# A change to a kernel

A Trainium2 kernel in raw Bass. Each change is traced through the code before it is run; then its result is given, and at the end why.

## The inputs

From the reference program:

~~~python
D_MODEL = 2048
BATCH = 1
SEQ = 256
DEPTH = 1
N_META = 16
SSM_WIDTH = D_MODEL // 2
SSM_GROUP = 16
SSM_GROUPS = SSM_WIDTH // SSM_GROUP
SSM_STATE = 64
DT_MIN = 1e-3
DT_MAX = 1e-1
HEAD_DIM = 128
N_HEADS = (D_MODEL // 2) // HEAD_DIM
N_KV_HEADS = 2
ATTN_WIDTH = N_HEADS * HEAD_DIM
KV_WIDTH = N_KV_HEADS * HEAD_DIM
WINDOW = 128
BLOCK = 128
N_BRANCH = 2
IN_COLS = SSM_WIDTH + ATTN_WIDTH + 2 * KV_WIDTH + N_BRANCH * D_MODEL
PEER_HEADS = 8
PEER_KEYS = 128
PEER_N_EXPERTS = PEER_KEYS * PEER_KEYS
PEER_QDIM = 256
PEER_TOPK = 16
PEER_TOKEN_BLOCK = 256
NORM_EPS = 1e-6
NEG_INF = -1e30
kernel_name = "hybrid_s5_swa_peer_encoder"
_drawn_inputs = setup_inputs
def setup_inputs(seed: int = 0) -> dict:
    key = jax.random.key(seed)
    ks = jax.random.split(key, 28)
    f32 = jnp.float32
    def nrm(k, shape, scale):
        return jax.random.normal(k, shape, f32) * scale
    G, P, C = SSM_GROUPS, SSM_STATE, SSM_GROUP
    n = jnp.arange(P, dtype=f32)
    return {
        "x": nrm(ks[0], (BATCH, SEQ, D_MODEL), 1.0),
        "meta_tokens": nrm(ks[1], (N_META, D_MODEL), 1.0),
        "norm_mix": 1.0 + nrm(ks[2], (DEPTH, D_MODEL), 0.05),
        "w_in": nrm(ks[3], (DEPTH, D_MODEL, IN_COLS), D_MODEL ** -0.5),
        "b_gate": nrm(ks[4], (DEPTH, N_BRANCH * D_MODEL), 0.02),
        "ssm_lam_re": -0.5 + nrm(ks[5], (DEPTH, 2, G, P), 0.01),
        "ssm_lam_im": math.pi * n + nrm(ks[6], (DEPTH, 2, G, P), 0.01),
        "ssm_log_dt": jax.random.uniform(ks[7], (DEPTH, 2, G), f32, math.log(DT_MIN), math.log(DT_MAX)),
        "ssm_b_re": nrm(ks[8], (DEPTH, 2, G, P, C), (2.0 * C) ** -0.5),
        "ssm_b_im": nrm(ks[9], (DEPTH, 2, G, P, C), (2.0 * C) ** -0.5),
        "ssm_c_re": nrm(ks[10], (DEPTH, 2, G, C, P), 0.5),
        "ssm_c_im": nrm(ks[11], (DEPTH, 2, G, C, P), 0.5),
        "ssm_d": nrm(ks[12], (DEPTH, SSM_WIDTH), 1.0),
        "ssm_w_glu": nrm(ks[13], (DEPTH, SSM_WIDTH, SSM_WIDTH), SSM_WIDTH ** -0.5),
        "ssm_b_glu": nrm(ks[14], (DEPTH, SSM_WIDTH), 0.02),
        "attn_sink": nrm(ks[15], (DEPTH, N_HEADS), 1.0),
        "w_proj_ssm": nrm(ks[16], (DEPTH, SSM_WIDTH, D_MODEL), SSM_WIDTH ** -0.5),
        "w_proj_attn": nrm(ks[17], (DEPTH, ATTN_WIDTH, D_MODEL), ATTN_WIDTH ** -0.5),
        "w_out": nrm(ks[18], (DEPTH, D_MODEL, D_MODEL), D_MODEL ** -0.5),
        "norm_ffn": 1.0 + nrm(ks[19], (DEPTH, D_MODEL), 0.05),
        "peer_w_q": nrm(ks[20], (DEPTH, D_MODEL, PEER_HEADS * PEER_QDIM), D_MODEL ** -0.5),
        "peer_k1": nrm(ks[21], (DEPTH, PEER_HEADS, PEER_KEYS, PEER_QDIM // 2), (PEER_QDIM // 2) ** -0.5),
        "peer_k2": nrm(ks[22], (DEPTH, PEER_HEADS, PEER_KEYS, PEER_QDIM // 2), (PEER_QDIM // 2) ** -0.5),
        "peer_u": nrm(ks[23], (DEPTH, PEER_N_EXPERTS, D_MODEL), D_MODEL ** -0.5),
        "peer_v": nrm(ks[24], (DEPTH, PEER_N_EXPERTS, D_MODEL), 0.5),
        "norm_final": 1.0 + nrm(ks[25], (D_MODEL,), 0.05),
    }
def setup_inputs(seed=0):
    import zlib
    import numpy as np
    out = dict(_drawn_inputs(seed))
    spreads = {}
    factors = {'b_gate': 5.237, 'ssm_lam_re': 6.799, 'ssm_b_glu': 5.101, 'attn_sink': 5.299}
    for name, (base, spread) in spreads.items():
        noise = np.random.default_rng([zlib.crc32(name.encode()), seed]).standard_normal(out[name].shape)
        drawn = base * np.exp(spread * noise) if base else spread * noise
        out[name] = __import__('jax').numpy.asarray(drawn.astype(out[name].dtype))
    for name, factor in factors.items():
        out[name] = (out[name] * factor).astype(out[name].dtype)
    return out
~~~

## The kernel

This version passes the check below. Parts that the changes do not touch are left out, as marked.

~~~python
from contextlib import ExitStack
import concourse.bass as bass
from concourse import mybir
import numpy as np
F32 = mybir.dt.float32
F32R = mybir.dt.float32r
BF16 = mybir.dt.bfloat16
U32 = mybir.dt.uint32
ALU = mybir.AluOpType
ACT = mybir.ActivationFunctionType
AX_X = mybir.AxisListType.X
P = 128
# ... lines 13 to 24 left out
PH, NK, TOPK = 8, 128, 16
# ... lines 26 to 48 left out
PAIRS = TT * PH // 2
PICKS = 2 * TOPK
# ... lines 51 to 55 left out
def build(nc, W, keys, par, bw, cw, meta, x, gffn, gfin, u_tab, v_tab, out):
    top = ExitStack()
    with top:
# ... lines 59 to 150 left out
        keyt = sbt(exp_, "keyt", [P, PH, 2, NK])
# ... lines 152 to 161 left out
        e2f = sbt(exp_, "e2f", [P, TT, PH * TOPK])
# ... lines 163 to 176 left out
        e1f = sbt(exp_, "e1f", [P, TT, PH * TOPK])
# ... lines 178 to 182 left out
        sct = sbt(exp_, "sct", [P, TT * PH, 2 * NK])
        exp_.close()
        acts = [late[:, 2 * ZW:2 * ZW + SEG * SEQ].rearrange("p (i t) -> p i t", i=SEG),
                hs2[:, 0, :].rearrange("p (i t) -> p i t", i=SEG),
                keyt[:, :, :, :].rearrange("p h s n -> p h (s n)"),
                sct[:, 0:PH, :]]
# ... lines 189 to 194 left out
        sct1 = sct[:, PH:2 * PH, :].rearrange("p h n -> p (h n)")
# ... lines 196 to 237 left out
        s_hf = sem("s_hf")
        s_uk = sem("s_uk")
        s_vp, s_ve = sem("s_vp"), sem("s_ve")
        s_qT = [sem("s_qT0"), sem("s_qT1")]
        s_sc, s_lg, s_nm, s_pe, s_pn, s_pt, s_pT, s_av, s_yb = (
            sem(n) for n in ("s_sc", "s_lg", "s_nm", "s_pe", "s_pn", "s_pt", "s_pT", "s_av", "s_yb"))
        s_al = sem("s_al")
        s_bw = sem("s_bw")
        s_cw = [sem("s_cw0"), sem("s_cw1")]
        s_scur, s_cpl = sem("s_scur"), sem("s_cpl")
        s_inH, s_inL = sem("s_inH"), sem("s_inL")
        s_cp = sem("s_cp")
        s_bt, s_bs, s_at = sem("s_bt"), sem("s_bs"), sem("s_at")
        s_acur, s_am, s_abm = sem("s_acur"), sem("s_am"), sem("s_abm")
        s_kb, s_kbs, s_eye = sem("s_kb"), sem("s_kbs"), sem("s_eye")
        s_bu = sem("s_bu")
        s_tb, s_abs, s_trg = sem("s_tb"), sem("s_abs"), sem("s_trg")
        s_ang = sem("s_ang")
        s_ab = sem("s_ab")
        s_gin = sem("s_gin")
        s_gst = sem("s_gst")
        s_oc, s_os = sem("s_oc"), sem("s_os")
        s_re = sem("s_re")
        s_y = sem("s_y")
        s_ye = sem("s_ye")
        s_gs = sem("s_gs")
        s_gc = [sem(f"s_gc{q}") for q in range(4)]
        s_gn = sem("s_gn")
        s_ga = [sem(f"s_ga{q}") for q in range(4)]
        s_gh = sem("s_gh")
        s_gp = [sem(f"s_gp{q}") for q in range(RING)]
        s_gel, s_sgg, s_glu, s_sig, s_ya = sem("s_gel"), sem("s_sgg"), sem("s_glu"), sem("s_sig"), sem("s_ya")
        s_ybh, s_ybl = sem("s_ybh"), sem("s_ybl")
        s_pm, s_msum = sem("s_pm"), sem("s_msum")
        s_mh, s_mT = sem("s_mh"), sem("s_mT")
        s_hs = sem("s_hs")
        s_key, s_gfd, s_gbd = sem("s_key"), sem("s_gfd"), sem("s_gbd")
        s_nf = sem("s_nf")
        s_sq2, s_ms2, s_rt2, s_t2, s_h2T = (
            sem(n) for n in ("s_sq2", "s_ms2", "s_rt2", "s_t2", "s_h2T"))
        s_fp, s_fq = sem("s_fp"), sem("s_fq")
        s_pq, s_front, s_rows = sem("s_pq"), sem("s_front"), sem("s_rows")
        s_third = sem("s_third")
        s_qp = sem("s_qp")
        s_ps, s_psc = sem("s_ps"), sem("s_psc")
        s_tk, s_gm, s_gex, s_eid = sem("s_tk"), sem("s_gm"), sem("s_gex"), sem("s_eid")
        s_u = [sem(f"s_u{i}") for i in range(UV)]
        s_vv = [sem(f"s_vv{i}") for i in range(UV)]
        s_dot = sem("s_dot")
        s_gl = sem("s_gl")
        s_eT, s_wp, s_wT, s_z, s_zero = sem("s_eT"), sem("s_wp"), sem("s_wT"), sem("s_z"), sem("s_zero")
        s_ex = sem("s_ex")
        s_sums, s_tot = sem("s_sums"), sem("s_tot")
        s_fsq, s_frt, s_fin, s_out = (sem(n) for n in ("s_fsq", "s_frt", "s_fin", "s_out"))
        s_fcp = sem("s_fcp")
        s_dt, s_du, s_dm, s_da, s_ar, s_ag = (sem(n) for n in ("s_dt", "s_du", "s_dm", "s_da", "s_ar", "s_ag"))
        s_oh, s_g, s_aw, s_dvd = (sem(n) for n in ("s_oh", "s_g", "s_aw", "s_dvd"))
        LAG = 2
        PICKS_FROM = 8
        FIRST_HALVES = ((), ((2, 0), (2, 1)), ((3, 0),), ((3, 1),), ((4, 0),), ((4, 1),), ((5, 0),), ((5, 1),))
        FIRST_MINUS = (((2, 0), (2, 1)), ((3, 0), (3, 1)), ((4, 0),), ((4, 1),), ((5, 0),), ((5, 1),), (), ((6, 0), (6, 1)))
        FIRST_OUT = ((0,), (1,), (2,), (), (3,), (), (4,), ())
        PPL = SPC
        PPC = SPC // 2
        gates_v = gates[:, :].rearrange("p (g t) -> p g t", g=GATES)
        SINES = 6
        CHOSEN = [(0, 0), (0, 1), (0, 2), (0, 3), (0, 4), (1, 0), (0, 5), (0, 6), (1, 1), (0, 7), (1, 2), (1, 3), (1, 4), (1, 5), (1, 6), (1, 7)]
        CHOSEN_BY = (1, 3, 6, 10, 14, 16)
        def chosen(T, h):
            return CHOSEN.index((T, h))
        def chosen_in(p):
            return range(CHOSEN_BY[p], CHOSEN_BY[p + 1]) if p + 1 < len(CHOSEN_BY) else range(0)
        def turned(p):
            return sum(h % 2 for T, h in CHOSEN[0:chosen(p // 4, 2 * (p % 4) + 1) + 1])
        def pair_of(T, h):
            return T * (PH // 2) + h // 2
        PQ_LOADS = (16, 15, 15, 15)
        def dense_load(k):
            return PQ_LOADS[k % 2] + k // 2 if k < XT else PQ_LOADS[k % RING] + (XT // 2 - 1 if k % RING < 2 else 0) + (k - XT) // RING + 1
        def input_tile(i):
# ... lines 318 to 324 stand in the diff
        def chunk_at(c):
            return PACK + 1 + c
        def halves_by(at):
            return max(0, min(64, 2 * (at - PACK - 1)))
        def bank_at(b):
            return PACK + 4 + 2 * b
        DENSE_V = PACK + 36
        DENSE_END = DENSE_V + 2 * XT + 1
        LAST = PICKS * (PAIRS - 1)
        TWICE = 2 * UV
        def input_place(m):
            k = m - TOPK
            if 0 <= k < TOPK and k % TWICE >= UV:
                return uv[:, m % UV, 1, :], s_vv[m % UV], k // TWICE
            uses = m // UV if m < TOPK else TOPK // UV + (k // TWICE if m < PICKS else TOPK // TWICE + (m - PICKS) // UV)
            return uv[:, m % UV, 0, :], s_u[m % UV], uses
        def freed_by(m):
            k = m - TOPK
            if m < TOPK + UV:
                return m - UV
            if m < TOPK + TWICE:
                return -1
            return m - TWICE if m < PICKS + UV else m - UV
        V_FIRST, U_ALL = TOPK // TWICE, (PICKS * PAIRS - TOPK // 2) // UV
        FINALS = ((0, slice(0, 4)), (1, slice(0, 3)), (1, slice(3, 4)))
        SQUARED, ROOTED = (4, 8, 10), (5, 9, 11)
        def tokens_of(p, r):
            return 4 * (r % 8) + r // 8 if p == PAIRS - 1 else r
        def output_place(m):
            k = m - LAST
            if k < 0 or k % TWICE < UV:
                return uv[:, m % UV, 1, :], s_vv[m % UV], V_FIRST + (m // UV if k < 0 else LAST // UV + k // TWICE)
            return uv[:, m % UV, 0, :], s_u[m % UV], U_ALL + k // TWICE
        block = top.enter_context(nc.Block())
        BODIES = CT // 2
        def behind(b, t, k):
            return (b, t - k) if t >= k else (b - 1, t - k + PPL)
        def place(t):
            return t // PPC, t % 2, t % PPC // 2
        def units(t):
            cc, way, jp = place(t)
            return slice(4 * jp + way, 4 * jp + way + 3, 2)
        def after(b, t):
            return (b, 1) if t < PPC else (b + 1, 0)
        flat_ring = ring[:, :, :].rearrange("p r d -> p (r d)")
        def whole(T):
            at = (0, 2 * D - WHOLE * P, 4 * D - 2 * WHOLE * P, 4 * D - WHOLE * P)[T % RING]
            return flat_ring[:, at:at + WHOLE * P].rearrange("p (k c) -> p k c", k=WHOLE)
        hX = xn[:, :, :].rearrange("p t d -> p (t d)")[:, (KT - WHOLE) * SEQ:].rearrange("p (k t) -> p k t", k=WHOLE)
        def gate_hi(q):
            return (parts1 if q // 2 else parts0)[:, 2 * (q % 2), :]
        def gate_lo(q):
            return (parts1 if q // 2 else parts0)[:, 2 * (q % 2) + 1, :]
        def gate_half(b, t, half):
            return HEADS // 2 + 4 * b + (2 * t + half) // 4, (2 * t + half) % 4
        def flat(ap):
            return ap.rearrange("p a n -> p (a n)")
        @block.sync
        def _(sp):
            def load_weights(n0, i):
                for s in range(RING):
                    sp.wait_ge(s_wdone, n0 + s + 1 + RING * i)
                    sp.dma_start(ring[:, (n0 + s) % RING, :],
                                 W[bass.ds(n0 + s + RING * i, 1), :, :].rearrange("a p n -> (a p) n")
                                 ).then_inc(s_w[(n0 + s) % RING], 16)
            sp.dma_start(xs[0:META, TT, :], meta).then_inc(s_x[TT], 16)
            for t in range(TT):
                sp.dma_start(xn[:, t, :], x[t * P:(t + 1) * P, :]).then_inc(s_x[t], 16)
            sp.dma_start(prm[:, :], par).then_inc(s_par, 16)
            with sp.Fori(0, W_Q // RING) as i:
                load_weights(0, i)
            def whole_weights(T):
                sp.wait_ge(s_wdone, RING + (W_Q + T - RING + 1 if T >= RING else W_V if T < 2 else W_Q))
                sp.dma_start(whole(T).rearrange("p k c -> p (k c)"), W[W_Q + T, :, 2 * PART * P:] if T < HEADS else
                             W[W_GATE + T - HEADS, :, 2 * PART * P:]).then_inc(s_gp[T % RING], 16)
            for ct in range(CT):
                cc = ct % 2
                if ct:
                    sp.wait_ge(s_bt, ct)
                sp.dma_start(bwt[:, :, :, :].rearrange("p d r s -> p (d r s)"), bw[ct, :, :]).then_inc(s_bw, 16)
# ... lines 405 to 472 left out
        def _(pool):
# ... lines 474 to 508 left out
            def input_rows_of(p, i):
                T, h, j = p // 4, 2 * (p % 4) + i // TOPK, i % TOPK
                m = PICKS * p + i
# ... lines 512 to 525 left out
            def output_rows_of(p, r):
                m = PICKS * p + r
# ... lines 528 to 530 left out
                if m < UV:
                    pool.wait_ge(s_dot, PICKS + m + 1)
                elif m < LAST + UV:
                    pool.wait_ge(s_ex, m + 1)
                elif m < LAST + TWICE:
                    pool.wait_ge(s_dot, m - LAST - UV + PICKS * PAIRS + 1)
# ... lines 537 to 542 left out
            for p in range(PAIRS + 1):
                for i in range(PICKS):
# ... lines 545 to 552 left out
        def _(act):
# ... lines 554 to 560 left out
            act.sem_inc(s_qp, 2)
            act.sem_inc(s_psc, 2)
# ... lines 563 to 773 left out
            def square(T):
                act.wait_ge(s_hs, 4 + 7 + T)
                spare = sct[:, PH:2 * PH, :].rearrange("p h n -> p (h n)") if T else uv[:, 1, 1, :]
# ... lines 777 to 788 left out
            def peer_query(q, pair):
                act.wait_ge(s_wdone, RING + W_PQ + 1 + q + 4 * pair)
                nc.scalar.activation(qp[:, q % 2, :], ps[:, 4 + q % 2, 0:SEQ], ACT.Copy).then_inc(s_qp, 1)
            def peer_scores(hh, pair):
                act.wait_ge(s_ps, hh + 2 * pair + 1)
                act.wait_ge(s_nf, 2)
                for T in range(TT):
                    ins = nc.scalar.activation(flat(sct[:, bass.ds(T * PH + hh + 2 * pair, 1), :]),
                                               ps[:, 6 + hh, T * 2 * NK:(T + 1) * 2 * NK], ACT.Copy, scale=st[:, 2 + T:3 + T])
                ins.then_inc(s_psc, 1)
            def gate_exp(k):
                T, h = CHOSEN[k]
                act.wait_ge(s_gm, k + 1)
                nc.scalar.activation(gw[:, pair_of(T, h), TOPK * (h % 2):TOPK * (h % 2 + 1)], tv[:, 2, :], ACT.Exp, bias=gsum[:, 0:1],
                                     accum_out=gsum[:, 1:2]).then_inc(s_gex, 1)
            for q in range(2):
                act.wait_ge(s_fp, q + 1)
                nc.scalar.activation(qp[:, q, 0:P], ps[:, 2 + q, 0:P], ACT.Copy).then_inc(s_fq, 1)
            act.wait_ge(s_fp, 3)
            act.wait_ge(s_nf, 1)
            nc.scalar.activation(sct0[:, :], ps[:, 0, 0:2 * NK], ACT.Copy, scale=st[:, 2:3]).then_inc(s_fq, 1)
            gate_exp(0)
            nc.scalar.activation(st[:, 14:15], st[:, 15:16], ACT.Sqrt)
            square(1)
            root(1)
            last_rows_T(1)
            for q in range(2):
                act.wait_ge(s_wdone, RING + W_PQ + 1 + q)
                nc.scalar.activation(qp[:, q, P:SEQ], ps[:, 2 + q, P:SEQ], ACT.Copy).then_inc(s_qp, 1)
            act.wait_ge(s_ps, 1)
            act.wait_ge(s_nf, 2)
            nc.scalar.activation(sct[:, PH, :], ps[:, 6, 2 * NK:4 * NK], ACT.Copy, scale=st[:, 3:4]).then_inc(s_psc, 1)
            def gelus(p, hh):
                act.wait_ge(s_dot, UV + PICKS * p + TOPK * (hh + 1))
                if p >= 2:
                    act.wait_ge(s_wp, 4 * (p - 1))
                at = slice(TOPK * hh, TOPK * (hh + 1))
                nc.scalar.activation(ga[:, p % 2, at], av[:, p % 2, at], ACT.Gelu_apprx_tanh, scale=st[:, 2 + p // 4:3 + p // 4]
                                     ).then_inc(s_gl, 1)
            def half_kept(at):
                for j in range(4):
                    if at:
                        act.wait_ge(s_tot, j + 2)
                    else:
                        act.wait_ge(s_ex, UV + PICKS * 4)
                        act.wait_ge(s_dm, 4 * XT)
                    nc.scalar.activation(half0[:, 512 * j:512 * (j + 1)], ps[:, at + j, :], ACT.Copy).then_inc(s_fcp, 1)
            def square_of(T, j):
                if T:
                    act.wait_ge(s_ex, UV + LAST + 8 * (j + 1))
                nc.scalar.activation(hs2[:, 1, 512 * j:512 * (j + 1)] if T else xn[:, 0, 512 * j:512 * (j + 1)], ps[:, (0 if T else 4) + j, :],
                                     ACT.Square, accum_out=fin[:, T, j:j + 1]).then_inc(s_fsq, 1)
            def turned_rows(n):
                i, c = n // 4, n % 4
                if i < XT:
                    act.wait_ge(s_dt, n + 1)
                    if i >= 2:
                        act.wait_ge(s_dm, 4 * (i - 2) + c + 1)
                    nc.scalar.activation(ring[:, 2 + i % 2, 512 * c:512 * (c + 1)], ps[:, 4 + n % 2, :], ACT.Copy).then_inc(s_du, 1)
                if i and c == 3:
                    act.wait_ge(s_dm, 4 * i)
                    if i - 1 >= 3 * SEG:
                        act.wait_ge(s_tk, (chosen(0, PH - 1) + 1) * 31)
                    nc.scalar.activation(act_tile(i - 1), ps[:, 6 + (i - 1) % 2, 0:SEQ], ACT.Copy).then_inc(s_da, 1)
            def act_gelu(k):
                act.wait_ge(s_ar, k + 1)
                nc.scalar.activation(acts[k], acts[k], ACT.Gelu_apprx_tanh).then_inc(s_ag, 1)
            def roots_of(part):
                T, at = FINALS[part]
                act.wait_ge(s_frt, part + 1)
                nc.scalar.activation(fin[:, T, 8 + at.start:8 + at.stop], fin[:, T, 4 + at.start:4 + at.stop], ACT.Sqrt).then_inc(s_fsq, 1)
            peer_query(2, 0)
            peer_query(3, 0)
            peer_scores(1, 0)
            act.wait_ge(s_tot, 1)
            nc.scalar.activation(scales, ps[:, 4, SEQ:2 * SEQ], ACT.Copy).then_inc(s_ag, 1)
            peer_query(0, 1)
            peer_query(1, 1)
            gate_exp(1)
            peer_query(2, 1)
            peer_scores(0, 1)
            peer_query(3, 1)
            peer_query(0, 2)
            peer_scores(1, 1)
            gate_exp(2)
            peer_query(1, 2)
            gelus(0, 0)
# ... lines 876 to 892 stand in the diff
                            half_kept(0)
                    for n in rounds_at(at):
                        turned_rows(n)
                        if n % (4 * SEG) == 8 and n > 4 * SEG:
                            act_gelu(n // (4 * SEG) - 1)
                    if i % 8 == 5 and i // 8 < len(exps):
                        gate_exp(exps[i // 8])
                    if i == TOPK + 1 and p < PAIRS:
                        gelus(p, 0)
                    if at == PACK:
                        for T in range(TT):
                            act.wait_ge(s_dt, 4 * XT + T + 1)
                            nc.scalar.activation(e12[:, :, T * P:(T + 1) * P], ps[:, 4 + T, 0:2 * P].rearrange("p (k n) -> p k n", k=2), ACT.Copy
                                                 ).then_inc(s_du, 1)
                            nc.scalar.activation(gateT[:, T * P:(T + 1) * P], ps[:, 4 + T, 2 * P:3 * P], ACT.Copy).then_inc(s_du, 1)
                        act_gelu(XT // SEG - 1)
                    if at == DENSE_END + 1:
                        half_kept(4)
                        for j in range(4):
                            square_of(0, j)
                    if p == PAIRS and i == TOPK:
                        roots_of(0)
            nc.scalar.activation(st[:, 14:15], st[:, 9:10], ACT.Sqrt)
            for j in range(3):
                square_of(1, j)
            roots_of(1)
            square_of(1, 3)
            roots_of(2)
        @block.vector
        def _(dve):
            dve.sem_inc(s_cpl, 16)
            dve.sem_inc(s_kbs, 2)
            dve.sem_inc(s_ab, 2)
            dve.sem_inc(s_oc, 2)
            dve.sem_inc(s_os, 2)
            dve.sem_inc(s_ang, 2)
            dve.sem_inc(s_ye, 2)
            dve.sem_inc(s_pm, 2)
            dve.sem_inc(s_hL, 4)
            dve.sem_inc(s_hs, 4)
            dve.sem_inc(s_dot, UV)
            n_v = [0]
            def step(ins):
                n_v[0] += 1
                ins.then_inc(s_v, 1)
                dve.wait_ge(s_v, n_v[0])
            step(nc.vector.memset(halfpi[:, :], HALF_PI))
            step(nc.vector.memset(magic[:, :], MAGIC))
            nc.vector.memset(st[:, :], 1.0).then_inc(s_ms, 1)
            def low(n, i=0):
                dve.wait_ge(s_high, nth_high(n) + 1 + RING * i)
                nc.vector.tensor_tensor(low_ring[:, n % RING, :], ring[:, n % RING, :],
                                        high_slot(n), ALU.subtract).then_inc(s_low, 1)
            def discretise():
                dve.wait_ge(s_par, 16)
                d = [disc[:, k, :] for k in range(24)]
                lre, lim, ldt = col("lam_re"), col("lam_im"), col("log_dt")
                yield step(nc.vector.tensor_scalar(d[0], ldt, 0.125, None, ALU.mult))
                yield step(nc.vector.tensor_scalar(d[1], d[0], float(1 / np.prod(np.arange(1.0, 11))), None, ALU.mult))
                for k in range(9, 0, -1):
                    yield step(nc.vector.scalar_tensor_tensor(d[1], d[1], float(1 / np.prod(np.arange(1.0, k + 1))), d[0],
                                                        ALU.add, ALU.mult))
                yield step(nc.vector.tensor_scalar(d[1], d[1], 1.0, None, ALU.add))
                for _ in range(3):
                    yield step(nc.vector.tensor_tensor(d[1], d[1], d[1], ALU.mult))
                yield step(nc.vector.tensor_tensor(d[2], lre, d[1], ALU.mult))
                yield step(nc.vector.tensor_scalar(d[2], d[2], -200.0, 1.0 / 128, ALU.max, ALU.mult))
                yield step(nc.vector.tensor_scalar(d[3], d[2], 1.0 / 720, None, ALU.mult))
                for k in range(5, 0, -1):
                    yield step(nc.vector.scalar_tensor_tensor(d[3], d[3], float(1 / np.prod(np.arange(1.0, k + 1))), d[2],
                                                        ALU.add, ALU.mult))
                for _ in range(7):
                    yield step(nc.vector.scalar_tensor_tensor(d[3], d[3], 2.0, d[3], ALU.add, ALU.mult))
                yield step(nc.vector.tensor_tensor(d[5], lim, d[1], ALU.mult))
                yield step(nc.vector.tensor_scalar(d[5], d[5], float(1 / (2 * np.pi)), None, ALU.mult))
                yield step(nc.vector.tensor_scalar(d[8], d[5], MAGIC, None, ALU.add))
                yield step(nc.vector.scalar_tensor_tensor(d[9], d[8], MAGIC, d[5], ALU.subtract, ALU.subtract))
                nc.vector.tensor_scalar(d[4], d[9], -1.0, None, ALU.mult).then_inc(s_f0, 1)
                yield step(nc.vector.tensor_scalar(d[10], d[3], 1.0, None, ALU.add))
                dve.wait_ge(s_trig0, 2)
                yield step(nc.vector.scalar_tensor_tensor(d[11], d[7], -2.0, d[7], ALU.mult, ALU.mult))
                yield step(nc.vector.tensor_scalar(d[12], d[11], 1.0, None, ALU.add))
# ... lines 975 to 1312 left out
            def select(n, src=None):
                T, h = CHOSEN[n]
                hd = T * PH + h
# ... lines 1316 to 1320 left out
                if n:
                    dve.wait_ge(s_psc, 3 + h)
# ... lines 1323 to 1354 left out
            def weights(p):
# ... lines 1356 to 1367 left out
                if p >= 2:
                    dve.wait_ge(s_ex, UV + PICKS * (p - 1))
# ... lines 1370 to 1437 left out
            for p in range(PAIRS + 1):
                T = p // 4
                picks = (ins for n in chosen_in(p) for ins in select(n))
                for i in range(PICKS):
                    m = PICKS * p + i
# ... lines 1443 to 1469 left out
        def _(pe):
# ... lines 1471 to 1817 left out
            def peer_query(q, pair, part):
                third = (q, pair) == (2, 0)
                if part == 0:
                    if third:
                        pe.wait_ge(s_third, 16)
                    else:
                        weights_in(W_PQ + q - 3, pair)
                    pe.wait_ge(s_qp, 1 + q + 4 * pair)
                w = w_third if third else wtile(W_PQ + q - 3, KT, P)
                for k in range(8 * part, 8 * part + 8):
                    ins = nc.tensor.matmul(ps[:, 4 + q % 2, 0:SEQ], w[:, k, :], h2T[:, k, :], start=(k == 0), stop=(k == KT - 1))
                if part:
                    ins.then_inc(s_wdone, 1)
            def peer_scores(q, pair):
                hh, half = q // 2, q % 2
                pe.wait_ge(s_key, 16)
                pe.wait_ge(s_qp, 3 + q + 4 * pair)
                if half == 0:
                    pe.wait_ge(s_psc, 1 + hh + 2 * pair)
                for T in range(TT):
                    ins = nc.tensor.matmul(ps[:, 6 + hh, T * 2 * NK + half * NK:T * 2 * NK + (half + 1) * NK],
                                           qp[:, half, T * P:(T + 1) * P],
                                           keyt[:, bass.ds(2 * pair + hh, 1), half, :].rearrange("p a n -> p (a n)"),
                                           start=True, stop=True)
                if half:
                    ins.then_inc(s_ps, 1)
            for half in range(2):
                pe.wait_ge(s_qp, 3 + half)
# ... lines 1846 to 1850 left out
            for part in range(2):
                peer_query(2, 0, part)
            def picked(p, r):
                m, T, q = PICKS * p + r, p // 4, tokens_of(p, r)
# ... lines 1855 to 1861 left out
                for n in range(4):
                    ins = nc.tensor.matmul(ps[32 * n:32 * n + 32, j, :], zd[:, p % 2, 32 * q:32 * q + 32],
                                           rows_in[:, n * 512:(n + 1) * 512], start=(p == 4 and r < 4),
                                           stop=(p % 4 == 3 and q >= PICKS - 4), skip_group_check=True)
                ins.then_inc(s_ex, 1)
            def totals(part):
                T, at = FINALS[part]
                pe.wait_ge(s_sums, 4)
                pe.wait_ge(s_fsq, SQUARED[part])
                nc.tensor.matmul(ps[:, 4 + part, at], sums[:, :, :].rearrange("p n c -> p (n c)"), fin[:, T, at], start=True, stop=True
                                 ).then_inc(s_tot, 1)
            def dense_inputs():
                for n in range(ROUNDS):
                    i, c = n // 4, n % 4
                    if i < XT:
                        if n == 0:
                            pe.wait_ge(s_third, 48)
                        if c == 0 and i >= 2:
                            pe.wait_ge(s_w[i % 2], 16 * dense_load(i))
                        if n >= 2:
                            pe.wait_ge(s_du, n - 1)
                        for k in range(4 * c, 4 * c + 4):
                            ins = nc.tensor.transpose(ps[:, 4 + n % 2, k % 4 * P:(k % 4 + 1) * P], input_tile(i)[:, k * P:(k + 1) * P], ident)
                        ins.then_inc(s_dt, 1)
                    if i:
                        pe.wait_ge(s_du, 4 * (i - 1) + c + 1)
                        if c == 0 and i >= 3:
                            pe.wait_ge(s_da, i - 2)
                        for k in range(4 * c, 4 * c + 4):
                            ins = nc.tensor.matmul(ps[:, 6 + (i - 1) % 2, 0:SEQ], ring[:, 2 + (i - 1) % 2, k * P:(k + 1) * P], h2T[:, k, :],
                                                   start=(k == 0), stop=(k == KT - 1))
                        ins.then_inc(s_dm, 1)
                    yield
            def picks_turned():
                pe.wait_ge(s_tk, 31 * len(CHOSEN))
                pe.wait_ge(s_du, 4 * XT)
                for T in range(TT):
                    for k, of in enumerate((e1f[:, T, :], e2f[:, T, :], gw[:, 4 * T:4 * T + 4, :].rearrange("p g k -> p (g k)"))):
                        ins = nc.tensor.transpose(ps[:, 4 + T, k * P:(k + 1) * P], of, ident)
                    ins.then_inc(s_dt, 1)
            def gates_spread():
                for h in range(64):
                    b, c = h // 4, h // 2
                    if h == 0:
                        pe.wait_ge(s_da, XT)
                    if h % 4 == 0 and b >= 2:
                        pe.wait_ge(s_aw, b - 1)
                    if h % 2 == 0:
                        pe.wait_ge(s_oh, 6 + 3 * c + 3)
                    for t in range(4 * (h % 2), 4 * (h % 2) + 4):
                        at = XT * (8 * (c % 2) + t)
                        for k in range(3):
                            ins = nc.tensor.matmul(ps[:, 6 + b % 2, at:at + XT], oh2[:, c % 2, :, t], oh1[:, c % 2, k, :, t],
                                                   start=(k == 0), stop=(k == 2), skip_group_check=True)
                    ins.then_inc(s_g, 1)
                    yield
            def dense_outputs():
                pe.wait_ge(s_aw, 16)
                pe.wait_ge(s_du, 4 * XT + 2 * TT)
                pe.wait_ge(s_fcp, 4)
                for j in range(4):
                    nc.tensor.matmul(ps[:, 4 + j, :], ident, half0[:, 512 * j:512 * (j + 1)], start=True, stop=False, skip_group_check=True)
                yield
                for k in range(XT):
                    pe.wait_ge(s_w[k % RING], 16 * dense_load(XT + k))
                    for T in range(TT):
                        for j in range(4):
                            for n in range(4):
                                ins = nc.tensor.matmul(ps[32 * n:32 * n + 32, (0 if T else 4) + j, :], act_tile(k)[:, T * P + j:(T + 1) * P:4],
                                                       ring[:, k % RING, n * 512:(n + 1) * 512], start=False,
                                                       stop=(T == 0 and k == XT - 1), skip_group_check=True)
                            if T == 0 and k == XT - 1:
                                ins.then_inc(s_tot, 1)
                        if T:
                            ins.then_inc(s_dvd, 1)
                        yield
            peer_scores(2, 0)
            peer_query(3, 0, 0)
            peer_query(3, 0, 1)
            pe.wait_ge(s_sums, 7)
            pe.wait_ge(s_qp, 3 + 2)
# ... lines 1943 to 1949 stand in the diff
                    if q == 0 and g > 1:
# ... lines 1951 to 1963 stand in the diff
                        next(spread)
                    if at >= DENSE_V:
                        next(outputs, None)
                    picked(p - 1, i)
                    if at == PACK:
                        picks_turned()
                    if DENSE_END <= at < DENSE_END + 4:
                        residual(1, at - DENSE_END)
                    if p == PAIRS and i == TOPK - 1:
                        totals(0)
                    if p == PAIRS and i == PICKS - 5:
                        totals(1)
            totals(2)
def lay_out(a):
    f = lambda n: np.asarray(a[n], np.float32) if np.asarray(a[n]).dtype != np.float32 else np.asarray(a[n])
    w_in = f("w_in")[0]
    def tiles(w):
        k, n = w.shape
        return w.reshape(k // P, P, n // P, P).transpose(2, 1, 0, 3).reshape(n // P, P, k)
    def rows(w, c):
        k, n = w.shape
        m = D // c
        return w.reshape(k // P // m, m, P, n // c, c).transpose(3, 0, 2, 1, 4).reshape(-1, P, D)
    q0, k0, v0, g0 = SSM_W, SSM_W + HEADS * HD, SSM_W + HEADS * HD + KVH * HD, SSM_W + HEADS * HD + 2 * KVH * HD
    glu = tiles(f("ssm_w_glu")[0]).reshape(CT // 2, 2, P, SSM_W).transpose(0, 2, 1, 3).reshape(CT // 2, P, D)
    proj = np.concatenate([tiles(f("w_proj_ssm")[0]), tiles(f("w_proj_attn")[0])], axis=2)
    W = np.concatenate([tiles(w_in[:, 0:q0]), tiles(w_in[:, k0:v0]), rows(w_in[:, v0:g0], KVH * HD),
                        tiles(w_in[:, q0:k0]), tiles(w_in[:, g0:]), glu, proj, rows(f("w_out")[0], 512),
                        tiles(f("peer_w_q")[0])])
    assert W.shape == (W_END, P, D), W.shape
    keys = np.stack([f("peer_k1")[0], f("peer_k2")[0]]).transpose(3, 1, 0, 2).reshape(P, PH * 2 * NK)
    def states(v):
        return v.reshape(2, CT, SPC // 2, 2, ST).transpose(3, 4, 1, 2, 0).reshape(P, NST)
    def column(v, n):
        return v.reshape(n, P).T
    t = np.arange(SEQ)
    dist = np.abs(t[:, None] - t[None, :]).astype(np.float32)
    bias = np.where(dist <= WINDOW, -dist, np.float32(-1e30)).astype(np.float32)
    alibi = np.concatenate([np.zeros((SEQ, META), np.float32), bias], 1).reshape(TT, P, L).transpose(1, 0, 2).reshape(P, TT * L)
    ldt = np.broadcast_to(f("ssm_log_dt")[0][:, :, None], (2, GROUPS, ST))
    par = np.concatenate([
        column(f("norm_mix")[0], KT), column(f("b_gate")[0], GATES), column(f("ssm_d")[0], CT),
        column(f("ssm_b_glu")[0], CT), np.broadcast_to(f("attn_sink")[0], (P, HEADS)),
        states(f("ssm_lam_re")[0]), states(f("ssm_lam_im")[0]), states(ldt),
        np.broadcast_to(np.arange(L, dtype=np.float32), (P, L)), np.eye(P, dtype=np.float32), alibi,
        np.broadcast_to(np.arange(TOPK, dtype=np.float32), (P, TOPK)), column(f("norm_ffn")[0], KT)], axis=1)
    bw = np.zeros((CT, SPC // 2, 2, GC, 2, 2, 2, ST), np.float32)
    cw = np.zeros((CT, 2, ST, SPC // 2, 2, 2, 2, GC), np.float32)
    for r, (bn, cn) in enumerate((("ssm_b_re", "ssm_c_re"), ("ssm_b_im", "ssm_c_im"))):
        bv = f(bn)[0].reshape(2, CT, SPC // 2, 2, ST, GC)
        cv = f(cn)[0].reshape(2, CT, SPC // 2, 2, GC, ST)
        for g in range(2):
            bw[:, :, g, :, :, r, g, :] = bv[:, :, :, g].transpose(1, 2, 4, 0, 3)
            cw[:, g, :, :, :, r, g, :] = cv[:, :, :, g].transpose(1, 4, 2, 0, 3)
    return {
        "W": W, "keys": keys, "par": par, "bw": bw.reshape(CT, P, 4 * P), "cw": cw.reshape(CT, P, SPC * 64),
        "meta": f("meta_tokens"), "x": f("x")[0], "gffn": np.broadcast_to(f("norm_ffn")[0], (P, D)),
        "gfin": np.broadcast_to(f("norm_final"), (P, D)), "u_tab": f("peer_u")[0], "v_tab": f("peer_v")[0],
    }
ORDER = ["W", "keys", "par", "bw", "cw", "meta", "x", "gffn", "gfin", "u_tab", "v_tab"]
def kernel(**inputs):
    import concourse.bacc as bacc
    from concourse.bass_utils import run_bass_kernel_spmd
    nc = bacc.Bacc("TRN2", target_bir_lowering=False, num_devices=1)
    laid = lay_out(inputs)
    arrays = {n: np.ascontiguousarray(laid[n]) for n in ORDER}
    aps = [nc.dram_tensor(n, arrays[n].shape, F32, kind="ExternalInput").ap() for n in ORDER]
    out = nc.dram_tensor("out", (SEQ, D), F32, kind="ExternalOutput").ap()
    build(nc, *aps, out)
    r = run_bass_kernel_spmd(nc, [arrays], core_ids=[0])
    return r.results[0]["out"].reshape(1, SEQ, D)
~~~

## The check

Each version is built for the chip and then run in the instruction-level simulator with its race detector on. The run must end, and the outputs must be finite and agree with the reference within bounds. A version can fail by a data race, a semaphore race, a deadlock, NaN or inf, wrong values, a read of memory that it has not written, or a refusal by the build. The simulator fills memory that was never written with NaN and refuses most reads of bytes that still belong to an earlier tile. The race detector takes semaphore waits and drains, with what follows from them, as order. Queue order serves between TensorE's matmuls and transposes, except in the row-tile case below; on another engine it does not order a compute instruction's write after an earlier compute instruction's read, whatever the distance. It also counts as data races, when nothing orders them, two engines on one PSUM bank and 32-partition quadrant, reads included; two matmuls from different row tiles of one tiling mode into one bank and quadrant; and two Pool instructions in which different Q7 cores both read or both write the same 16 partitions, the cores being counted from each operand's start partition. A wait on an engine's compute instruction covers its earlier compute instructions. Most reads of SBUF or PSUM bytes last written under another tensor's name are refused, padding included.

## Change 1, to the kernel above

~~~diff
--- before.py
+++ after.py
@@ -318,7 +318,7 @@
             return (hs2[:, 0, :], late[:, 2 * ZW:2 * ZW + D])[i] if i < 2 else ring[:, i % 2, :]
         ROUNDS = 4 * (XT + 1)
         def rounds_by(at):
-            return min(max(0, 7 * (at - PICKS) // 6), ROUNDS)
+            return min(max(0, 9 * (at - PICKS - 8) // 7), ROUNDS)
         def rounds_at(at):
             return range(rounds_by(at), rounds_by(at + 1))
         PACK = next(at for at in range(PICKS * PAIRS) if rounds_by(at) == ROUNDS)
@@ -876,17 +876,15 @@
             peer_query(2, 2)
             peer_scores(0, 2)
             peer_query(3, 2)
-            peer_query(0, 3)
             peer_scores(1, 2)
-            peer_query(1, 3)
-            peer_query(2, 3)
-            peer_scores(0, 3)
-            peer_query(3, 3)
-            peer_scores(1, 3)
             for p in range(1, PAIRS + 1):
                 exps = list(chosen_in(p))
                 for i in range(PICKS):
                     at = PICKS * p + i
+                    if p == 1 and i in (1, 3, 5, 7):
+                        peer_query(i // 2, PH // 2 - 1)
+                    if p == 1 and i in (5, 8):
+                        peer_scores(i // 8, PH // 2 - 1)
                     if i == 0:
                         gelus(p - 1, 1)
                         if p == PAIRS // 2 + 1:
@@ -1943,7 +1941,7 @@
             nc.tensor.matmul(ps[:, 4, SEQ:2 * SEQ], ones, roots_on[:, :, :].rearrange("p t n -> p (t n)"), start=True, stop=True).then_inc(s_tot, 1)
             peer_scores(3, 0)
             pe.wait_ge(s_ag, 1)
-            for g in range(1, PH // 2):
+            for g in range(1, PH // 2 - 1):
                 for q in range(4):
                     for part in range(2):
                         peer_query(q, g, part)
@@ -1951,13 +1949,18 @@
                         peer_scores(3, g - 1)
                     if q:
                         peer_scores(q - 1, g)
-            peer_scores(3, PH // 2 - 1)
-            pe.wait_ge(s_qp, 2 + 16)
-            pe.wait_ge(s_psc, 2 + PH)
+            peer_scores(3, PH // 2 - 2)
             inputs, spread, outputs = dense_inputs(), gates_spread(), dense_outputs()
             for p in range(1, PAIRS + 1):
                 for i in range(PICKS):
                     at = PICKS * p + i
+                    if p == 1 and i < 8:
+                        peer_query(i // 2, PH // 2 - 1, i % 2)
+                    if p == 1 and i in (3, 4, 7, 8):
+                        peer_scores((3, 4, 7, 8).index(i), PH // 2 - 1)
+                    if p == 1 and i == 8:
+                        pe.wait_ge(s_qp, 2 + 16)
+                        pe.wait_ge(s_psc, 2 + PH)
                     for n in rounds_at(at):
                         next(inputs)
                     for _ in range(halves_by(at) - halves_by(at - 1)):
~~~

### Trace

1. Hunks in order.
   - (a) `rounds_by` becomes `9 * (at - PICKS - 8) // 7`. This moves `PACK`, `chunk_at`, `halves_by`, `bank_at`, `DENSE_V` and `DENSE_END`.
   - (b) ACT: the pair-3 `peer_query`/`peer_scores` leave the preamble and go to p=1, i=1,3,5,7 and i=5,8. They touch `qp`, banks 4-7, `s_qp` and `s_psc`.
   - (c) PE: the `g` loop stops at pair 2.
   - (d) PE: `peer_scores(3, 2)` closes the preamble. Pair-3 queries go to p=1, i=0..7, scores to i=3,4,7,8, and the waits `s_qp >= 18` and `s_psc >= 10` to i=8.

2. Sizes. PAIRS = 2*8//2 = 8 and PICKS = 32. The `keyt` view of 8 tiles of 256 gives SEG = 8, and four `acts` segments give XT = 32, so ROUNDS = 132. The old PACK needs 7x >= 792, so x = 114 and at = 146. The new one needs 9y >= 924, so y = 103 and at = 143. DENSE_V goes 182 to 179 and DENSE_END 247 to 244. `rounds_by(40)=0` and `rounds_by(41)=1`, so round 0 falls at at=40, which is p=1, i=8.

3. Does any PE round precede the moved waits? At i=8 the PE order is `peer_scores` q=3, then `pe.wait_ge(s_qp, 18)` and `s_psc 10`, then `next(inputs)`. Round 0 writes bank 4, and rounds from n=4 write bank 6. Both follow the waits. The increments reach exactly 3+3+12 = 18 and 3+1+6 = 10. Closed.

4. `s_qp` values. The copy (q, pair) brings it to 3+q+4*pair.
   - PE i=0, query (0,3) part 0 waits 13, the copy of (2,2), which frees bank 4.
   - i=2, query (1,3) waits 14, the copy of (3,2), which frees bank 5.
   - i=4 waits 15, and ACT gives it at its i=1.
   - i=6 waits 16, given at ACT i=3.
   - Scores q=0 at i=3 waits 15, q=1 at i=4 waits 16, q=2 at i=7 waits 17 (ACT i=5), q=3 at i=8 waits 18 (ACT i=7).
   - ACT copies wait on part 1 at PE i=1,3,5,7, never later than their own i, so the two orders interlock without a cycle.

5. Can ACT overwrite `qp` before scores read it? Copy (2,3) overwrites `qp[:,0]`, read by scores q=0 at PE i=3. Its `s_wdone` comes from PE i=5, and MATMULs complete in program order per the Trainium skill's tensor engine page. Copy (3,3) overwrites `qp[:,1]`, read at i=4, and waits for i=7. Copies (0,3) and (1,3) come after scores (2,2) and (3,2), both issued before query (0,3). All four are ordered.

6. `peer_scores(3, 2)` now precedes query (0,3). It waits `s_qp` 14, which ACT `peer_query(3, 2)` supplies. Its `s_ps` becomes 6, what ACT `peer_scores(1, 2)` waits for. Scores q=0 of pair 3 waits `s_psc` 7 and q=2 waits 8, the copies (0,2) and (1,2), so banks 6 and 7 are free. ACT at i=5 issues query (2,3), then `peer_scores(0)`, which needs PE i=4.

7. Is a PSUM group disturbed? Query parts 0 and 1 now have `picked(0, i)` between them. That writes `ps[..., j, :]`; the T=0 sums are read back by `half_kept(0)` from banks 0-3, and the query sits in bank 4 or 5. Per the Trainium skill's PSUM page, `first_mm` clears bits only in its own bank and quadrants. The open group survives.

8. Could PE, ACT and DVE form a ring at p=1? ACT reaches `gate_exp(3)` at i=5 only after PE i=5, and so after `picked(0, 0..4)`. Formerly `turned_rows(6)` at at=37 made the same demand. PE now stalls at i=8 on `s_psc` 10 until ACT has passed i=5 and run its `peer_scores` copy at i=8. Formerly ACT had then released `s_du` 7, and round 9 at at=40 (i=8) needed 8, so PE stopped in the same iteration. `gelus(0, 1)` at ACT i=0 needs only dots of pair 0, and comes before every moved item. No new ring.

9. DVE needs of `s_psc`: `select(n)` waits 3+h. p=0 takes h=1,2 (4, 5); p=1 takes h=3,4 (6, 7) and (1,0). All those copies stay in the preamble. p=2 asks for h=5,6,7 (8, 9, 10), given by the preamble and by ACT at p=1, i=5 and i=8.

10. Buffers reused by the dense part. Turned tiles go to ring slots 2 and 3. `turned_rows(0)` waits `s_dt` 1, which follows every pair-3 query on PE. `keyt` becomes an act tile at i=17, n=71, long after scores. Tile 24 into `sct` comes at n=103, now at=120 instead of 121, and keeps its `s_tk` 310 wait. Loads into ring slots 0 and 1 are issued in left-out SP lines; PE waits `s_w` at `dense_load`, and load counts are unchanged.

11. PACK earlier: `picks_turned` at 143 (p=4, i=15) waits `s_tk` 496, so select 15 must finish. ACT issues `gate_exp(14)` at at=133 and `gate_exp(15)` at 141, both before its PACK wait at 143. DVE's first chunk is named at 144, i=16. Does DVE emit select 15 before that? The pacing is left out. Four selects of 31 steps in 32 iterations suggest 4 per iteration, and the ACT spacing of 8 agrees; 62 steps then end at i=15. No printed line shows a clash, though this is the thinnest margin.

12. Later positions. Halves start at 145; bank b is complete at 146+2b and `bank_at` is 147+2b, the same offsets as before. `s_fcp` 4 comes from `half_kept(0)` at at=160, before DENSE_V = 179. The last T=0 dense step is at 242 and the last T=1 step at 243; `residual(1, ...)` runs 244-247 and `half_kept(4)` at 245. `square_of(1, j)` waits for `s_ex` in the last pair, after the residuals.

13. At ACT, PACK (i=15) now precedes `gelus(4, 0)` at i=17. The PACK wait needs `s_dt` 129 and 130 from PE, past `picked(3, 15)`, which depends on pair 3's weights and not pair 4's. `act_gelu(3)` waits `s_ar` 4, whose DVE line is left out.

14. Weighing. The moved query chain keeps every bank, `qp` and count dependency. The riskiest new access is the query accumulation split around `picked` in bank 4 or 5, closed by the `s_qp` wait at part 0. The remaining risk is a deadlock if DVE's left-out pick pacing ends after i=15 of p=4. The forecast is a pass.

Verdict before the run: it passes the check (chance of passing: 77 in 100).

### Result

The version passed the check. It also gave the right result on a Trainium2 chip.

## Why change 1 passed

A near version deadlocked:

~~~text
DeadlockException: Deadlock detected!
simulate(): machine quiescent with 5 timeline(s) still parked — deadlock:
  Core 0: PE waits for ACT, ACT waits for DVE, DVE waits for PE.
  The program has branches, so an instruction said to be still to come may never run.
  Core 0: PE is stuck at I-15541 (EventSemaphore, just before kernel.py:1861): s_fcp (Sem242) is 0 and must be >= 1. ACT I-4967 (Activation, kernel.py:835) would add 1, but comes 10 instructions after I-4952, where ACT is stuck; 3 more instructions would add to it.
[cut]
~~~

From that version to this one:

~~~diff
--- before.py
+++ after.py
@@ -319,5 +319,5 @@
         ROUNDS = 4 * (XT + 1)
         def rounds_by(at):
-            return min(max(0, 5 * (at - PICKS - 8) // 4), ROUNDS)
+            return min(max(0, 9 * (at - PICKS - 8) // 7), ROUNDS)
         def rounds_at(at):
             return range(rounds_by(at), rounds_by(at + 1))
@@ -882,10 +882,10 @@
                 for i in range(PICKS):
                     at = PICKS * p + i
-                    if i == 0:
-                        gelus(p - 1, 1)
                     if p == 1 and i in (1, 3, 5, 7):
                         peer_query(i // 2, PH // 2 - 1)
                     if p == 1 and i in (5, 8):
                         peer_scores(i // 8, PH // 2 - 1)
+                    if i == 0:
+                        gelus(p - 1, 1)
                         if p == PAIRS // 2 + 1:
                             half_kept(0)
~~~

The easiest thing to break is the ACT insertion beside `if i == 0:`. That block holds `gelus(p - 1, 1)` and, under `p == PAIRS // 2 + 1`, `half_kept(0)`. Here the moved query and scores calls stand before the block, so `half_kept(0)` still runs at p=5, i=0. It copies the first token tile's sums out of banks 0-3 and raises `s_fcp` to 4. PE can then pass the waits inside the `picked` calls for pair 4, where `start=(p == 4 and r < 4)` restarts those banks.

In the near version the calls stood after `gelus`, so the nested `if p == PAIRS // 2 + 1:` fell under `if p == 1 and i in (5, 8):`. With PAIRS = 8 that asks for p=1 and p=5 together, so `half_kept(0)` never ran. The message agrees: `s_fcp` is 0, and only four increments remain (I-4967 and three more), likely those of `half_kept(4)`. ACT is parked before them on DVE, and DVE on PE. With both calls there would be eight.

The slope also differs, but 5/4 gives PACK 146, the former kernel's value, and explains no missing increment. The rest holds by counts: the PE wait `1 + q + 4 * pair` frees the bank before each moved query, PE order with ACT's `s_wdone` wait keeps each `qp` half until its scores have read it, and `s_qp` 18 and `s_psc` 10 precede round 0 at at=40.

The trace in hindsight. The forecast was right. Steps 3 to 6 decided it: recounted, the moved chain waits 13, 14, 15, 16 for queries and 15 to 18 for scores, each supplied in time. Step 12 names `half_kept(0)` at at=160 but ties it only to `DENSE_V`. It did not check that the insertion keeps the call under `if i == 0:`, nor that `picked` for pair 4 needs it; that wait is in left-out lines and shows only in the near version's message. Step 11 guessed DVE's pace of 4 steps per iteration from left-out lines, and step 13 left `s_ar` open. The pass settles that neither deadlocks; the simulator pass does not establish the guessed pace.

To carry over. When calls are inserted inside a loop next to a nested `if`, check which condition each following nested line now belongs to, and count the increments that other engines wait for from it.
